# A change to a kernel

A Trainium2 kernel in Tile for eight cores. Each change is traced through the code before it is run; then its result is given, and at the end why.

## The inputs

From the reference program:

~~~python
D_MODEL = 1024
BATCH = 1
SEQ = 512
DEPTH = 2
GRID_W = 64
CTX_LEN = 256
HEAD_DIM = 64
MIX_WIDTH = D_MODEL
NA_WIDTH = MIX_WIDTH // 4
NA_HEADS = NA_WIDTH // HEAD_DIM
NA_WIN_ROWS = 8
NA_WIN_COLS = 16
SSD_WIDTH = MIX_WIDTH // 2
SSD_HEADDIM = 64
SSD_HEADS = SSD_WIDTH // SSD_HEADDIM
SSD_GROUPS = 2
SSD_HEADS_PER_GROUP = SSD_HEADS // SSD_GROUPS
SSD_STATE = 128
SSD_CONV = 5
SSD_CHUNK = 128
SSD_CONV_CH = SSD_WIDTH + 2 * SSD_GROUPS * SSD_STATE
GQA_WIDTH = MIX_WIDTH - NA_WIDTH - SSD_WIDTH
GQA_Q_HEADS = GQA_WIDTH // HEAD_DIM
GQA_KV_HEADS = GQA_Q_HEADS // 2
GQA_REP = GQA_Q_HEADS // GQA_KV_HEADS
Q_BLOCK = 128
ROPE_THETA = 10000.0
ROPE_PAIRS = HEAD_DIM // 4
NA_IN = 3 * NA_WIDTH
SSD_IN = SSD_WIDTH + SSD_CONV_CH + 2 * SSD_HEADS
GQA_IN = GQA_WIDTH + 2 * GQA_KV_HEADS * HEAD_DIM
IN_WIDTH = NA_IN + SSD_IN + GQA_IN
FFN_HIDDEN = -(-(8 * D_MODEL) // (3 * 256)) * 256
EPS = 1e-6
kernel_name = 'hybrid_na_ssd_gqa_dit_block'
~~~

The reference program's inputs, by name, type and shape, before any split over the cores:

~~~text
x: bfloat16 [1, 512, 1024]
c: bfloat16 [1, 1024]
ctx: bfloat16 [1, 256, 1024]
c_ctx: bfloat16 [1024]
mod_w: bfloat16 [2, 1024, 6144]
mod_b: bfloat16 [2, 6144]
norm_attn_w: bfloat16 [2, 1024]
norm_ffn_w: bfloat16 [2, 1024]
w_in: bfloat16 [2, 1024, 2832]
na_rpb: bfloat16 [2, 4, 15, 31]
ssd_conv_w: bfloat16 [2, 5, 1024]
ssd_conv_b: bfloat16 [2, 1024]
ssd_dt_bias: bfloat16 [2, 2, 8]
ssd_a_log: bfloat16 [2, 2, 8]
ssd_d: bfloat16 [2, 8]
ssd_norm_w: bfloat16 [2, 512]
q_norm_w: bfloat16 [2, 64]
k_norm_w: bfloat16 [2, 64]
w_out: bfloat16 [2, 1024, 1024]
ffn_w_gate: bfloat16 [2, 1024, 2816]
ffn_w_up: bfloat16 [2, 1024, 2816]
ffn_w_down: bfloat16 [2, 2816, 1024]
final_norm_w: bfloat16 [1024]
~~~

## The kernel

This version passes the check below. Parts that the changes do not touch are left out, as marked.

~~~python
import math
import numpy as np
import ml_dtypes
from contextlib import ExitStack
import concourse.bass as bass
from concourse import mybir
A = mybir.AluOpType
F = mybir.ActivationFunctionType
AX = mybir.AxisListType
BF = mybir.dt.bfloat16
F32 = mybir.dt.float32
EPS = 1e-6
# ... lines 13 to 29 left out
def _tables():
    i = np.arange(128)
    ident = np.eye(128)
# ... lines 33 to 38 left out
    cs = np.clip(c - 8, 0, 48)
# ... lines 40 to 54 left out
def kernel(tc, ins, outs):
# ... lines 56 to 61 left out
    V, S, T, G = nc.vector, nc.scalar, nc.tensor, nc.gpsimd
# ... lines 63 to 67 left out
    with ExitStack() as es:
        one = es.enter_context(tc.sbuf_pool(name="one", bufs=1))
        two = es.enter_context(tc.sbuf_pool(name="two", bufs=2))
        pb1 = es.enter_context(tc.psum_pool(name="pb1", bufs=4))
        pb2 = es.enter_context(tc.psum_pool(name="pb2", bufs=2))
        def sb(shape, dt=BF, name=None, pool=one, tag=None):
            return pool.tile(shape, dt, name=name, tag=tag or name)
        def ps1(n=512, dt=F32):
            return pb1.tile([128, n], dt, name="p1", tag="p1")
        def ps2(n=1024, dt=F32):
            return pb2.tile([128, n], dt, name="p2", tag="p2")
        cur = {"p": None, "ops": []}
        def nosync(a, b):
            tc.add_manual_dep(a.ins, b.ins.name, mybir.DependencyInfo(mybir.DependencyClass.NoSync, mybir.DependencyReason.DATA), reason="table order")
        anchor = {"V": None, "T": None}
        def late(ins_, eng="V"):
            if anchor[eng] is not None:
                nosync(ins_, anchor[eng])
            return ins_
# ... lines 87 to 91 left out
        def act(out, in_, func, **kw):
            ins_ = S.activation(out=out, in_=in_, func=func, **kw)
            if cur["p"] is not None:
                nosync(ins_, cur["p"])
            cur["ops"].append(ins_)
            return ins_
        spq = []
        def ld(o, i, q=None):
            if q is not None:
                return q.dma_start(out=o, in_=i)
            d = nc.sync.dma_start(out=o, in_=i)
            if spq:
                nosync(d, spq[-1])
            spq.append(d)
            return d
        tbf = sb([128, 832], name="tbf")
        ident = tbf[:, 0:128]
# ... lines 109 to 112 left out
        smb = sb([82, 128], name="smb")
        G.memset(smb[:], 0.0)
        modw = [sb([128, 8, 768], name="modw0", tag="modw")]
        mw0 = ins["mod_w"][0].rearrange("(k p) n -> p k n", p=128)
        xinh = [sb([128, 3, 1024], name=f"xin{hf}", tag=f"fp{hf}") for hf in range(2)]
        ld(sma[0:8, :], ins["c"][0, :].rearrange("(k p) -> k p", p=128))
        ld(sma[8:16, :], ins["c_ctx"].rearrange("(k p) -> k p", p=128))
        ld(tbf[:, 0:128], bfs_d[:, 0:128])
        for k in (0, 4):
            ld(modw[0][:, k:k + 4, :], mw0[:, k:k + 4, bass.ds(pid * 768, 768)])
        ld(sma[16:32, :], ins["norm_attn_w"].rearrange("l (k p) -> (l k) p", p=128))
        ld(sma[32:38, :], ins["mod_b"][0][bass.ds(pid * 768, 768)].rearrange("(i p) -> i p", p=128))
        for hf in range(2):
            ld(xinh[hf][:, 0:2, :], ins["x"][0, hf * 256:(hf + 1) * 256, :].rearrange("(t p) d -> p t d", p=128))
            ld(xinh[hf][:, 2, :], ins["ctx"][0, hf * 128:(hf + 1) * 128, :])
        def load_small():
            ld(tbf[:, 128:832], bfs_d[:, 128:832])
# ... lines 130 to 139 stand in the diff
                ld(pad[:, 64:95], ins["na_rpb"][l][bass.ds(hd, 1)].rearrange("h a b -> (h a) b"))
                padd = nc.dram_tensor(f"rpadd{l}", [15 * 160], BF)
                ld(padd[:].rearrange("(a b) -> a b", b=160), pad[:])
                pads.append(padd)
        pads = []
        def transposed(src, n, name, dt):
            p = ps1(n, BF)
            T.transpose(p[:, 0:n], src[:], ident[0:n, 0:n])
# ... lines 148 to 155 left out
        def load_win(l, poke=None):
# ... lines 157 to 159 left out
            src = ins["w_in"][l].rearrange("(k p) n -> p k n", p=128)
            for dst, off, n in (
# ... lines 162 to 164 left out
                ld(w[:, :, dst:dst + n], src[:, :, bass.ds(off, n)])
            ld(w[:, :, WT + 128:WT + 144], src[:, :, 2304:2320])
            win.append(w)
        def load_par(l):
            p = {}
            sp = sb([128, 40], name=f"sp{l}")
            ld(sp[:, 0:16], ins["ssd_dt_bias"][l].rearrange("d h -> (d h)").partition_broadcast(128))
            ld(sp[:, 16:32], ins["ssd_a_log"][l].rearrange("d h -> (d h)").partition_broadcast(128))
            ld(sp[:, 32:40], ins["ssd_d"][l].partition_broadcast(128))
            qkw = sb([128, 3, 64], name=f"qkw{l}")
            ld(qkw[:, 0], ins["q_norm_w"][l].partition_broadcast(128))
            ld(qkw[:, 1], ins["k_norm_w"][l].partition_broadcast(128))
            padd = pads[l]
            nb = sb([128, 15, 64], name=f"nb{l}", tag="nb")
            G.memset(nb[64:, 0, :], 0.0)
            base = padd[:]
            src = bass.AP(base.tensor, 16, [[1, 64], [160, 15], [1, 64]])
            ld(nb[0:64, :, :], src)
            src = bass.AP(base.tensor, 16, [[1, 64], [160, 14], [1, 64]])
            ld(nb[64:128, 1:15, :], src)
            p["raw"] = (sp, qkw, nb)
            par.append(p)
        def prep_par(l):
            p = par[l]
            diag = sb([128, 3, 5, 128], name=f"diag{l}", tag="diag")
            for j in range(3):
                for k in range(5):
                    lo = 64 if j == 2 else 0
                    late(V.tensor_scalar(out=diag[lo:, j, k, lo:], in0=ident[lo:, lo:], scalar1=cwall[lo:, j, l * 5 + k:l * 5 + k + 1], scalar2=None, op0=A.mult))
            p["cb"], p["diag"] = cwall[:, :, 10 + l:11 + l], diag
        def prep_rest(l):
            p = par[l]
            sp, qkw, nb = p["raw"]
            spo = sb([128, 5], F32, name=f"spo{l}")
# ... lines 199 to 206 stand in the diff
            late(V.tensor_copy(out=qkf[:, 1], in_=qkw[:, 1]))
            late(V.tensor_copy(out=qkf[:, 2], in_=qkw[:, 1]))
            p["qk"] = qkf
        def prep_rope(l):
# ... lines 211 to 214 left out
            V.tensor_tensor(out=cw_[:], in0=cost[:], in1=qkf[:].unsqueeze(2).to_broadcast([128, 3, 2, 64]), op=A.mult)
            for g_ in range(3):
                for b_ in range(2):
                    w_ = qkf[:, g_].rearrange("p (a b c) -> p a b c", a=2, b=2)[:, :, 1 - b_, :].unsqueeze(1).to_broadcast([128, 2, 2, 16])
# ... lines 219 to 221 left out
        def prep_bias(l):
# ... lines 223 to 225 left out
            for a, b in ((0, 8), (8, 15)):
                pf = ps1()
                n_ = (b - a) * 64
                late(T.matmul(pf[:, 0:n_], lhsT=flip, rhs=nb[:, a:b, :].rearrange("p e w -> p (e w)"), start=True, stop=True), "T")
                V.tensor_tensor(out=nb[:, a:b, :], in0=pf[:, 0:n_].rearrange("p (e w) -> p e w", w=64), in1=namask.unsqueeze(1).to_broadcast([128, b - a, 64]), op=A.add)
# ... lines 231 to 235 left out
            def second():
                for kt in range(4):
                    pt = ps1(256, BF)
                    for i in range(2):
                        T.transpose(pt[:, i * 128:(i + 1) * 128], nbm[:, i, kt * 128:(kt + 1) * 128], ident)
                    S.activation(out=nbmT[:, kt, :], in_=pt[:, 0:256], func=F.Copy)
            return second
        def load_ffn(l, poke=None):
# ... lines 244 to 250 stand in the diff
            g_, u_, d_ = sb([128, 8, 352], name=f"wg{l}", tag="wg"), sb([128, 8, 352], name=f"wu{l}", tag="wu"), sb([128, 3, 1024], name=f"wd{l}", tag="wd")
            ld(g_[:], ins["ffn_w_gate"][l].rearrange("(k p) n -> p k n", p=128))
            ld(u_[:], ins["ffn_w_up"][l].rearrange("(k p) n -> p k n", p=128))
            ld(d_[:, 0:2, :], ins["ffn_w_down"][l][0:256].rearrange("(k p) n -> p k n", p=128))
            ld(d_[0:96, 2, :], ins["ffn_w_down"][l][256:352])
# ... lines 256 to 262 stand in the diff
        V.memset(onesb[:], 1.0)
        xres = sb([128, 2, 384], F32, name="xres")
        upad = sb([128, 3, 776], name="upad")
        for a, b in ((0, 2), (514, 518), (774, 776)):
            G.memset(upad[:, :, a:b], 0.0)
        vall = sb([128, 6, 2, 65], name="vall")
        G.memset(vall[:, :, :, 64:65], 1.0)
# ... lines 270 to 273 left out
        def load_rope():
            for t_, d_ in ((cost, cos_d), (sint, sin_d)):
                ld(t_[:, 0], d_[bass.ds(half * 256, 256), :].rearrange("(t p) d -> p t d", p=128))
                for g_ in range(2):
                    ld(t_[:, 1 + g_], d_[g_ * 256:(g_ + 1) * 256, :].rearrange("(t p) d -> p t d", p=128))
        def wsetup():
# ... lines 280 to 286 stand in the diff
        cwall = snw2 = None
        table(SILT)
        csil = sb([128, 8, 2], F32, name="csil")
        act(out=csil[:], in_=smat[:, 0:16].rearrange("p (c k) -> p k c", c=2), func=F.Silu)
        sc4 = sb([128, 8, 4], name="sc4")
        V.tensor_copy(out=sc4[:, :, 0:2], in_=csil[:])
        V.tensor_tensor(out=sc4[:, :, 2:4], in0=csil[:], in1=sc4[:, :, 0:2], op=A.subtract)
        def gather(pairs, body):
            with tc.collective(replica_groups=GROUP, shared_outs=[d for d, _ in pairs], sems=len(pairs)) as cc:
                def send(i, **kw):
                    d, s = pairs[i]
                    kw = kw or dict(repeat="R p f -> S p R f")
                    n = cc.remote_dma_broadcast_einops(d, s, remote_sem=cc.sems[i], **kw)
                    cc.wait_inc(cc.sems[i], n, acquire=[d])
                return body(send)
        mods = []
        def modulation_mm(l):
            ps = ps1()
            for i in range(6):
                for k in range(8):
                    T.matmul(ps[:, i * 4:(i + 1) * 4], lhsT=modw[l][:, k, i * 128:(i + 1) * 128], rhs=sc4[:, k, :], start=(k == 0), stop=(k == 7))
            pv = ps[:, 0:24].rearrange("p (i c) -> p i c", c=4)
            mt = sb([128, 6, 2], F32, name=f"mt{l}")
            V.tensor_tensor(out=mt[:], in0=pv[:, :, 0:2], in1=modb[l].unsqueeze(2).to_broadcast([128, 6, 2]), op=A.add)
            V.tensor_tensor(out=mt[:], in0=mt[:], in1=pv[:, :, 2:4], op=A.add)
            return mt
        def modulation(l, mt):
            m = {}
            nown = sb([128, 2], F32, name=f"nown{l}")
            if l == 0:
                mg = sb([128, 8, 12], F32, name=f"mg{l}")
                gather([(mg[:], mt[:].rearrange("p i c -> p (i c)"))], lambda send: send(0))
# ... lines 319 to 321 left out
                V.scalar_tensor_tensor(out=t[:], in0=mv[:, 8:16, :], scalar=1.0, in1=nrma[:, l, :].unsqueeze(2).to_broadcast([128, 8, 2]), op0=A.add, op1=A.mult)
# ... lines 323 to 325 left out
            else:
                own = mt
                sg1 = sb([128, 8, 2], F32, name="sg1")
                gather([(sg1[:], mt[:, 3, :])], lambda send: send(0))
# ... lines 330 to 333 left out
            def own_scale():
                V.tensor_copy(out=nown[:, 0:1], in_=nrma[:, l, bass.ds(pid, 1)])
                V.tensor_copy(out=nown[:, 1:2], in_=nrmf[:, l, bass.ds(pid, 1)])
                for j in range(2):
                    V.tensor_scalar(out=og[:, j, :], in0=own[:, 1 + 3 * j, :], scalar1=1.0, scalar2=nown[:, j:j + 1], op0=A.add, op1=A.mult)
# ... lines 339 to 341 left out
                own_scale()
            m["os"] = (own[:, 0, :], own[:, 3, :])
            m["gate"] = (own[:, 2, :], own[:, 5, :])
# ... lines 345 to 359 stand in the diff
            yy = sb([128, 8], F32, name="rqy", pool=two)
            t_ = sb([128, 8], F32, name="rqt", pool=two)
            x_, y_, t_ = xx[:, 0:n], yy[:, 0:n], t_[:, 0:n]
# ... lines 363 to 369 stand in the diff
                V.tensor_tensor(out=t_, in0=y_, in1=y_, op=A.mult)
                V.scalar_tensor_tensor(out=t_, in0=t_, scalar=-0.5, in1=x_, op0=A.mult, op1=A.mult)
                V.scalar_tensor_tensor(out=o_, in0=t_, scalar=1.5, in1=y_, op0=A.add, op1=A.mult)
# ... lines 373 to 376 left out
        for hf in range(2):
            for j in range(3):
                t = hf * 3 + j
                if t != 1:
                    sq = sb([128, 1024], name="sqx", tag="fr0")
                    act(out=sq[:], in_=xinh[hf][:, j, :], func=F.Square, accum_out=ss[:, t:t + 1])
# ... lines 383 to 394 stand in the diff
                for j in range(3):
                    T.matmul(pt[:, j * 128:(j + 1) * 128], lhsT=xinh[hf][:, j, k * 128:(k + 1) * 128], rhs=dgs[hf][:, j, :], start=True, stop=True)
                for lo, hi, c in ((0, 256, 0), (256, 384, 1)):
                    if (c == 0 and k % 8 != 3) or (k % 8 == 3 and c == 1):
                        act(out=hB[hf][:, k, lo:hi], in_=pt[:, lo:hi], func=F.Identity, scale=mods[0]["g"][:, k, c:c + 1], bias=mods[0]["sh"][:, k, c:c + 1])
                    else:
                        anchor["V"] = V.tensor_scalar(out=hB[hf][:, k, lo:hi], in0=pt[:, lo:hi], scalar1=mods[0]["g"][:, k, c:c + 1], scalar2=mods[0]["sh"][:, k, c:c + 1], op0=A.mult, op1=A.add)
        def load_misc():
            for hf in range(2):
                pt = ps1(384, BF)
                for j in range(3):
                    T.transpose(pt[:, j * 128:(j + 1) * 128], xown[:, hf * 3 + j, :], ident)
                V.tensor_copy(out=xres[:, hf, :], in_=pt[:, :])
            load_ffn(0)
            modw.append(sb([128, 8, 768], name="modw1", tag="modw"))
            mw1 = ins["mod_w"][1].rearrange("(k p) n -> p k n", p=128)
            for i in range(6):
                ld(modw[1][:, :, i * 128:(i + 1) * 128], mw1[:, :, bass.ds(pid * 128 + i * 1024, 128)])
        def warm(n):
            p = ps1()
            for i in range(n):
                T.matmul(p[:, 0:512].rearrange("p (a b) -> p a b", a=4), lhsT=ident, rhs=ident.unsqueeze(1).to_broadcast([128, 4, 128]), start=True, stop=True)
        def chunks_of(hf):
            return (hf * 2, hf * 2 + 1, 4 + hf)
        def rsq(dst, src, scale):
            act(out=dst, in_=src, func=F.Ln, scale=scale, bias=epst[0:src.shape[0], 0:1])
            act(out=dst, in_=dst, func=F.Exp, scale=-0.5)
        def bcast_rows(rcol, n):
            p = ps1()
            for j in range(n):
                T.matmul(p[:, j * 128:(j + 1) * 128], lhsT=rcol[:, j:j + 1].to_broadcast([128, 128]), rhs=ident, start=True, stop=True)
            o = sb([128, 384], name="rb", pool=two)
            S.activation(out=o[:, 0:n * 128], in_=p[:, 0:n * 128], func=F.Copy)
            return o
        def send_stats(hf, nt, dst):
            sq = sb([128, 384], name="sq2", pool=two)
            act(out=sq[:, 0:nt], in_=xres[:, hf, 0:nt], func=F.Square)
            def later():
                p = ps1()
                for j in range(nt // 128):
                    T.matmul(p[:, j:j + 1], lhsT=sq[:, j * 128:(j + 1) * 128], rhs=onesb[:, 0:1], start=True, stop=True)
                V.tensor_scalar(out=dst[:], in0=p[:, 0:nt // 128], scalar1=1.0 / 1024, scalar2=EPS / 8, op0=A.mult, op1=A.add)
            return later
        def row_scale(nt, st):
            nj = nt // 128
            tot = sb([128, 3], F32, name="tot", pool=two)
            V.tensor_reduce(out=tot[:, 0:nj], in_=st[:].rearrange("p r t -> p t r"), axis=AX.X, op=A.add)
            rc = sb([128, 3], name="rc", pool=two)
            rsq_v(rc[:, 0:nj], tot[:, 0:nj], nj)
            return rc
        def rows_of(rc, nt):
            p = ps1()
            for j in range(nt // 128):
                T.matmul(p[:, j * 128:(j + 1) * 128], lhsT=rc[:, j:j + 1].to_broadcast([128, 128]), rhs=ident, start=True, stop=True)
            return p
        def make_h(hf, nt, rc, g, sh, dst):
            p = rows_of(rc, nt)
            xn = sb([128, 384], F32, name="xn", pool=two)
            for lo, hi, c in ((0, 256, 0), (256, 384, 1)):
# ... lines 454 to 468 stand in the diff
        G.memset(kna_[64:65, :], 1.0)
# ... lines 470 to 476 stand in the diff
            nt = 256 if l == 1 else 384
            out_ = []
            def sbsc(mid):
                n = dict(sb=384, sc=nt)
                p = ps2()
                for k in range(8):
                    for j, nm in enumerate(("sb", "sc")):
                        T.matmul(p[:, j * 512:j * 512 + n[nm]], lhsT=W[:, k, WC[nm]:WC[nm] + 128], rhs=h[:, k, 0:n[nm]], start=(k == 0), stop=(k == 7))
                    mid(k)
                for j, nm in enumerate(("sb", "sc")):
                    cm_out(nm, n[nm], p[:, j * 512:j * 512 + 512])
            def cm(nm):
                n = nt if nm == "sc" else 384
                p = ps1()
                for k in range(8):
                    T.matmul(p[:, 0:n], lhsT=W[:, k, WC[nm]:WC[nm] + 128], rhs=h[:, k, 0:n], start=(k == 0), stop=(k == 7))
                cm_out(nm, n, p)
            def cm_out(nm, n, p):
                if nm == "kq":
# ... lines 496 to 498 left out
                else:
                    j = ("sb", "sc", "zx").index(nm)
                    lo = 64 if nm == "zx" else 0
                    V.tensor_copy(out=upad[lo:, j, 2 + hf * 256:2 + (hf + 1) * 256], in_=p[lo:, 0:256])
# ... lines 503 to 509 stand in the diff
                p = ps1()
                for k in range(8):
                    anchor["T"] = T.matmul(p[:, 0:WTN], lhsT=h[:, k, j * 128:(j + 1) * 128], rhs=W[:, k, WT:WT + WTN], start=(k == 0), stop=(k == 7))
                S.activation(out=vall[:, ci, :, 0:64], in_=p[:, 0:128].rearrange("p (b d) -> p b d", b=2), func=F.Copy)
                anchor["V"] = V.tensor_copy(out=dtr[:, :, ci:ci + 1], in_=p[:, 128:144].rearrange("p (d h) -> p d h", d=2)[:, :, bass.ds(pid, 1)])
                S.activation(out=qgr[:, t, :], in_=p[:, 144:208], func=F.Copy)
                S.activation(out=qk9[:, 3 + t, :], in_=p[:, 208:272], func=F.Copy)
            return dict([("sbsc", sbsc)] + [(nm, lambda nm=nm: cm(nm)) for nm in ("sb", "sc", "zx", "kq")] + [(f"t{j}", lambda j=j: tm(j)) for j in range(3)])
        es.enter_context(tc.manual_schedule(engines={mybir.EngineType.PE}))
        for l in range(2):
            last = l == 1
            m = mods[l]
            P = par[l]
            nt = 256 if last else 384
            nq = 2 if last else 3
            nch = 4 if last else 6
            if l == 0:
                mx_in = gemm_tiles()
                warm(8)
# ... lines 529 to 534 stand in the diff
                wsetup()
                m["own_scale"]()
                prep_par(0)
                load_misc()
            qall, kna, qgr, qk9, sz, dtr = mx_in
            qna = sb([65, 384], name="qna")
            qg = sb([65, 384], name="qg")
            GU = ((0, 128), (1, 128), (2, 96))
            def conv(j):
                lo = 64 if j == 2 else 0
                o = sb([128, 768], name=f"cT{j}")
                p = ps2()
                nctx = 0 if (last and j == 1) else 256
                for k in range(5):
                    T.matmul(p[lo:, 0:512], lhsT=P["diag"][lo:, j, k, lo:], rhs=upad[lo:, j, k:k + 512], start=(k == 0), stop=(k == 4))
                if nctx:
                    for k in range(5):
                        T.matmul(p[lo:, 512:768], lhsT=P["diag"][lo:, j, k, lo:], rhs=upad[lo:, j, 516 + k:516 + k + 256], start=(k == 0), stop=(k == 4))
                act(out=o[lo:, 0:512 + nctx], in_=p[lo:, 0:512 + nctx], func=F.Silu, bias=P["cb"][lo:, j, :])
                return o
            def dt_chain():
                v = sb([128, 2, 6], F32, name="v")
                V.tensor_tensor(out=v[:], in0=dtr[:], in1=P["dtb"].unsqueeze(2).to_broadcast([128, 2, 6]), op=A.add)
                av = sb([128, 2, 6], F32, name="av")
                V.scalar_tensor_tensor(out=av[:], in0=v[:], scalar=-1.0, in1=v[:], op0=A.mult, op1=A.max)
                act(out=av[:], in_=av[:], func=F.Exp, scale=-1.0)
                act(out=av[:], in_=av[:], func=F.Ln, bias=1.0)
                dt = sb([128, 2, 6], F32, name="dt")
                V.scalar_tensor_tensor(out=dt[:], in0=v[:], scalar=0.0, in1=av[:], op0=A.max, op1=A.add)
                aexp = sb([128, 2], F32, name="aexp")
                act(out=aexp[:], in_=P["alog"], func=F.Exp)
                dta = sb([128, 2, 6], F32, name="dta")
                V.scalar_tensor_tensor(out=dta[:], in0=dt[:], scalar=-1.0, in1=aexp[:].unsqueeze(2).to_broadcast([128, 2, 6]), op0=A.mult, op1=A.mult)
# ... lines 568 to 593 left out
            def tok_x(xsT, te):
# ... lines 595 to 597 left out
                xtok = sb([128, 6, 64], name="xtok")
# ... lines 599 to 604 left out
            def decay(d, dhl):
                tri = trif if d == 0 else trib
                pa = ps2()
# ... lines 608 to 613 left out
            def decay_mask(d, nac):
                msk = maskf if d == 0 else maskb
                pa = dps[d]
                for ci in range(nch):
                    T.matmul(pa[:, ci * 128:(ci + 1) * 128], lhsT=ident, rhs=msk, start=False, stop=True, skip_group_check=True)
                x_ = sb([128, 6, 128], name=f"ee{d}")
                for ci in range(nch):
                    act(out=x_[:, ci, :], in_=pa[:, ci * 128:(ci + 1) * 128], func=F.Exp, bias=nac[:, d * 6 + ci:d * 6 + ci + 1])
                ee[d] = x_
            def states(te, btok, xw):
                pst = ps2()
                for ci in range(6):
                    T.matmul(pst[:, ci * 128:(ci + 1) * 128], lhsT=btok[:, ci * 128:(ci + 1) * 128], rhs=xw[:, ci].rearrange("p d c -> p (d c)"), start=True, stop=True)
                for d, order in ((0, (4, 5, 0, 1, 2, 3)), (1, (5, 4, 3, 2, 1, 0))):
                    for a, b in zip(order[:-1], order[1:]):
                        src = pst[:, a * 128 + d * 64:a * 128 + d * 64 + 64]
                        if a == order[0]:
                            V.tensor_copy(out=hall[:, d, b, :], in_=src)
                        else:
                            V.scalar_tensor_tensor(out=hall[:, d, b, :], in0=hall[:, d, a, :], scalar=te[:, 12 + d * 6 + a:13 + d * 6 + a], in1=src, op0=A.mult, op1=A.add)
                hb = sb([128, 2, 6, 64], name="hb")
                V.tensor_copy(out=hb[:], in_=hall[:])
                return hb
            def decay_sum():
                f_ = lambda t: t[:].rearrange("p c n -> p (c n)")[:, 0:nch * 128]
                V.tensor_tensor(out=f_(ee[0]), in0=f_(ee[0]), in1=f_(ee[1]), op=A.add)
            def intra(bT, cTt):
                n_ = nch * 128
                pg = ps2()
                for ci in range(nch):
                    s_ = slice(ci * 128, (ci + 1) * 128)
                    T.matmul(pg[:, s_], lhsT=bT[:, s_], rhs=cTt[:, s_], start=True, stop=True)
                wT = sb([128, 6, 128], name="wT")
                f_ = lambda t: t[:].rearrange("p c n -> p (c n)")[:, 0:n_]
                V.tensor_tensor(out=f_(wT), in0=f_(ee[0]), in1=pg[:, 0:n_], op=A.mult)
                return wT
            def c_scaled(cTt):
                n_ = nch * 128
                cs = []
                for d in range(2):
                    c_ = sb([128, 768], name=f"cs{d}")
                    V.tensor_tensor(out=c_[:, 0:n_], in0=cTt[:, 0:n_], in1=eb[d][:, 0:n_], op=A.mult)
# ... lines 656 to 677 stand in the diff
                S.activation(out=qsq[:], in_=qk9[:], func=F.Square)
                r9 = sb([128, 9], F32, name="r9")
                V.tensor_reduce(out=r9[:], in_=qsq[:], axis=AX.X, op=A.add)
                rsq(r9[:], r9[:], 1.0 / 64)
                V.tensor_tensor(out=qk9[:], in0=qk9[:], in1=r9[:].unsqueeze(2).to_broadcast([128, 9, 64]), op=A.mult)
                q33 = qk9[:].rearrange("p (g t) d -> p g t d", g=3)
                qkb = sb([128, 9, 64], name="qkb")
                qb33 = qkb[:].rearrange("p (g t) d -> p g t d", g=3)
                cw_, sw_ = P["rope"]
                V.tensor_tensor(out=qb33[:, :, 2, :], in0=q33[:, :, 2, :], in1=P["qk"][:], op=A.mult)
                rt = sb([128, 3, 2, 64], F32, name="rt", tag="fr1")
                for g_ in range(3):
                    src = q33[:, g_, 0:2, :].rearrange("p t (a b c) -> p (t a) b c", a=2, b=2)
                    dst = rt[:, g_].rearrange("p t (a b c) -> p (t a) b c", a=2, b=2)
                    sn = sw_[:, g_].rearrange("p t (a b c) -> p (t a) b c", a=2, b=2)
                    for b_ in range(2):
                        V.tensor_tensor(out=dst[:, :, b_, :], in0=src[:, :, 1 - b_, :], in1=sn[:, :, b_, :], op=A.mult)
                V.tensor_tensor(out=q33[:, :, 0:2, :], in0=q33[:, :, 0:2, :], in1=cw_[:], op=A.mult)
                V.tensor_tensor(out=qb33[:, :, 0:2, :], in0=q33[:, :, 0:2, :], in1=rt[:], op=A.add)
                return qkb
            def gqa_tr(qkb):
                pt = ps1(384, BF)
                for t in range(nq):
                    T.transpose(pt[0:64, t * 128:(t + 1) * 128], qkb[:, t, :], ident)
                V.tensor_copy(out=qg[0:64, 0:nt], in_=pt[0:64, 0:nt])
                pt = ps1(768, BF)
                for t in range(6):
                    ci = chunks_of(t // 3)[t % 3]
                    T.transpose(pt[0:64, ci * 128:(ci + 1) * 128], qkb[:, 3 + t, :], ident)
                S.activation(out=kg[0:64, :], in_=pt[0:64, 0:768], func=F.Copy)
            mxs = {}
            def max_of(br, i, q_, k_):
# ... lines 710 to 713 left out
                p = ps1()
# ... lines 715 to 725 left out
            def max_row(br, q_):
                nm = sb([128, 3], name=f"nm{br}")
# ... lines 728 to 761 left out
            def shift_consts():
                cst = sb([128, 3, 2, 2], F32, name="cst")
                shl = sb([128, 8, 4], name="shl")
                V.tensor_copy(out=shl[:, :, 0:2], in_=m["shf"])
                V.tensor_tensor(out=shl[:, :, 2:4], in0=m["shf"], in1=shl[:, :, 0:2], op=A.subtract)
                p = ps1()
                for i, w_ in GU:
                    for j, ww in enumerate((wg[l], wu[l])):
                        o_ = (i * 2 + j) * 4
                        for k in range(8):
                            T.matmul(p[0:w_, o_:o_ + 4], lhsT=ww[:, k, i * 128:i * 128 + w_], rhs=shl[:, k, :], start=(k == 0), stop=(k == 7))
                for i, w_ in GU:
                    pv = p[0:w_, i * 8:i * 8 + 8].rearrange("p (j c) -> p j c", c=4)
                    V.tensor_copy(out=cst[0:w_, i], in_=pv[:, :, 0:2])
                    V.tensor_tensor(out=cst[0:w_, i], in0=cst[0:w_, i], in1=pv[:, :, 2:4], op=A.add)
                return cst
            y1 = sb([128, 8, nt], name="y1", tag="fp0")
            y3 = sb([128, 8, 2 * nt // 128], F32, name="y3")
# ... lines 780 to 789 left out
            V.tensor_copy(out=qk9[:, 0:3, :], in_=qgr[:, bass.ds(half * 3, 3), :])
            g1["kq"]()
# ... lines 792 to 808 left out
            if l == 0:
                load_win(1)
                load_par(1)
# ... lines 812 to 822 left out
            xsT = conv(2)
            table(EXPT)
            btok = tok_b(bT)
            cs = c_scaled(cTt)
# ... lines 827 to 833 stand in the diff
                max_of(1, 2, qg, kg)
            r2 = max_row(1, qg)
            pT0 = exps(0, qna, kna)
            hb = states(te, btok, xw)
            r2()
# ... lines 839 to 845 stand in the diff
            njj = 2 * nt // 128
            rcy = sb([128, 6], name="rcy")
            yatT = sb([128, nt], name="yatT")
            cst = []
            def body(send):
# ... lines 851 to 853 left out
                pt = ps1(384, BF)
                for i in range(nq):
                    T.transpose(pt[:, i * 128:(i + 1) * 128], yatt[:, i, :], ident)
                V.tensor_copy(out=yatT[:], in_=pt[:, 0:nt])
                send(2)
# ... lines 859 to 865 stand in the diff
                        V.scalar_tensor_tensor(out=xres[:, hf, lo:hi], in0=delta[:, lo:hi], scalar=m["gate"][gi][:, c:c + 1], in1=xres[:, hf, lo:hi], op0=A.mult, op1=A.add)
            nj = nt // 128
            aT = sb([128, 2, 3, 384], name="aT")
            hA = [sb([128, 8, nt], name=f"hA{hf}") for hf in range(2)]
            hAs = [sb([128, nt], name=f"hAs{hf}") for hf in range(2)]
            stA = [sb([128, nj], F32, name=f"stA{hf}") for hf in range(2)]
            stAg = [sb([128, 8, nj], F32, name=f"stAg{hf}") for hf in range(2)]
# ... lines 873 to 879 left out
            if not last:
                hB = [sb([128, 8, 384], name=f"hB{hf}") for hf in range(2)]
                hBs = [sb([128, 384], name=f"hBs{hf}") for hf in range(2)]
                stB = [sb([128, nj], F32, name=f"stB{hf}") for hf in range(2)]
                stBg = [sb([128, 8, nj], F32, name=f"stBg{hf}") for hf in range(2)]
# ... lines 885 to 899 left out
            def body(send_i):
# ... lines 901 to 916 left out
                def gu(hf, i, w_, mid=None):
                    gu_out(hf, i, w_, gu_mm(hf, i, w_, mid))
# ... lines 919 to 929 left out
                            anchor["V"] = V.scalar_tensor_tensor(out=aT[0:w_, hf, i, lo:hi], in0=tu[0:w_, lo:hi], scalar=cst[0][0:w_, i, 1, c:c + 1], in1=sg[0:w_, lo:hi], op0=A.add, op1=A.mult)
                def down(hf, mid=None):
                    for f in range(8):
                        pd = ps1()
                        for i, w_ in GU:
                            T.matmul(pd[:, 0:nt], lhsT=wd[l][0:w_, i, f * 128:(f + 1) * 128], rhs=aT[0:w_, hf, i, 0:nt], start=(i == 0), stop=(i == 2))
                        if f % 2:
                            S.activation(out=fp[hf][:, f, :], in_=pd[:, 0:nt], func=F.Copy)
                        else:
                            V.tensor_copy(out=fp[hf][:, f, :], in_=pd[:, 0:nt])
                        if mid and f == 4:
                            mid()
                    send(f"fr{hf}", rearrange="R p S f -> S p R f")
                def reduce_ffn(hf):
                    pr = ps1()
                    for r in range(8):
                        T.matmul(pr[:, 0:nt], lhsT=ident, rhs=fr[hf][:, r, :], start=(r == 0), stop=(r == 7))
                    residual(hf, pr, 1)
                    if not last:
                        fin = send_stats(hf, nt, stB[hf])
                        def fin2():
                            fin()
                            send(f"stB{hf}")
                        return fin2
                    else:
                        xw_ = sb([128, 256], name="xwf", pool=two)
                        V.tensor_scalar(out=xw_[:], in0=xres[:, hf, 0:256], scalar1=fw[:, 0:1], scalar2=None, op0=A.mult)
                        pt = ps1(256, BF)
                        for j in range(2):
                            T.transpose(pt[:, j * 128:(j + 1) * 128], xw_[:, j * 128:(j + 1) * 128], ident)
                        V.tensor_copy(out=fo[hf][:], in_=pt[:, 0:256].rearrange("p (j f) -> p j f", j=2))
                        send(f"fo{hf}")
                        fin = send_stats(hf, nt, fst[hf])
                        def fin2():
                            fin()
                            send(f"fst{hf}")
                        return fin2
                def next_h(hf):
                    rc = row_scale(nt, stBg[hf])
                    def fin():
                        make_h(hf, nt, rc, mods[1]["og"][:, 0, :], mods[1]["os"][0], hBs[hf])
# ... lines 971 to 982 stand in the diff
                    dl = sb([128, 384], F32, name="dl", pool=two)
                    V.tensor_tensor(out=dl[:, 0:nt], in0=pa[:, 0:nt], in1=rby[hf][:, 0:nt], op=A.mult)
                    residual(hf, dl, 0)
                fins = []
                for hf in range(2):
                    pb = ps1()
                    for h in range(4):
                        T.matmul(pb[:, 0:nt], lhsT=wo2[:, h, :], rhs=y1[:, 2 * h + hf, :], start=(h == 0), stop=(h == 3))
                    residual(hf, pb, 0)
                    for lo, hi, c in ((0, 256, 0), (256, 384, 1)):
                        if hi <= nt:
# ... lines 994 to 1003 stand in the diff
                gu_out(0, *GU[0], pg0)
                gu_out(0, *GU[1], pg1)
                gu(0, *GU[2])
                down(0)
                mid_rows(1)
                if not last:
                    prep_par(1)
                    prep_rest(1)
# ... lines 1012 to 1031 stand in the diff
                else:
                    down(1)
                    reduce_ffn(1)()
            gather(list(prs.values()), body)
            if last:
                for hf in range(2):
                    tot = sb([128, 2], F32, name="totf", pool=two)
                    V.tensor_reduce(out=tot[:], in_=fsg[hf][:].rearrange("p r t -> p t r"), axis=AX.X, op=A.add)
# ... lines 1040 to 1045 left out
~~~

## The check

Each version is built for the chip and then run in the instruction-level simulator with its race detector on. The run must end, and the outputs must be finite and agree with the reference within bounds. A version can fail by a data race, a semaphore race, a deadlock, NaN or inf, wrong values, a read of memory that it has not written, or a refusal by the build. The simulator fills memory that was never written with NaN and refuses most reads of bytes that still belong to an earlier tile. Tile gives a tile its slot at its first write; tiles of one tag take their slots in the order in which the code first writes them, while other ready work may be reordered; a deadlock over slots is found when the kernel is built.

## Change 1, to the kernel above

~~~diff
--- before.py
+++ after.py
@@ -130,10 +130,12 @@
             for j, off, lo, n in ((0, grp * 128 + 512, 0, 128), (1, grp * 128 + 768, 0, 128), (2, pid * 64, 64, 64)):
                 ld(smb[j * 12:j * 12 + 10, lo:lo + n], ins["ssd_conv_w"][:, :, bass.ds(off, n)].rearrange("l k p -> (l k) p"))
                 ld(smb[j * 12 + 10:j * 12 + 12, lo:lo + n], ins["ssd_conv_b"][:, bass.ds(off, n)])
-            ld(smb[36:52, 0:64], ins["ssd_norm_w"].rearrange("l (r p) -> (l r) p", p=64))
+            for a in range(2):
+                ld(smb[36:52, a * 64:a * 64 + 64], ins["ssd_norm_w"].rearrange("l (r p) -> (l r) p", p=64))
             ld(smb[52:68, :], ins["norm_ffn_w"].rearrange("l (k p) -> (l k) p", p=128))
             ld(smb[68:76, :], ins["final_norm_w"].rearrange("(k p) -> k p", p=128))
             ld(smb[76:82, :], ins["mod_b"][1].rearrange("(i r p) -> i r p", p=128, r=8)[:, bass.ds(pid, 1), :].rearrange("i r p -> (i r) p"))
+        def load_pads():
             for l in range(2):
                 pad = sb([15, 160], name=f"rpad{l}")
                 G.memset(pad[:], 0.0)
@@ -199,8 +201,8 @@
             late(V.tensor_copy(out=spo[:], in_=sp[:, :].rearrange("p (j h) -> p j h", h=8)[:, :, bass.ds(pid, 1)].rearrange("p j h -> p (j h)")))
             p["dtb"] = spo[:, 0:2]
             p["alog"] = spo[:, 2:4]
-            dd = sb([128, 64], name=f"dd{l}")
-            V.tensor_scalar(out=dd[64:, :], in0=ident[64:, 64:], scalar1=spo[64:, 4:5], scalar2=None, op0=A.mult)
+            dd = sb([128, 128], name=f"dd{l}")
+            V.tensor_scalar(out=dd[:], in0=ident, scalar1=spo[:, 4:5], scalar2=None, op0=A.mult)
             p["dd"] = dd
             qkf = sb([128, 3, 64], F32, name=f"qkf{l}")
             late(V.tensor_scalar(out=qkf[:, 0], in0=qkw[:, 0], scalar1=0.125, scalar2=None, op0=A.mult))
@@ -244,7 +246,8 @@
             wo = sb([128, 8, 128], name=f"wo{l}", tag="wo")
             if poke is not None:
                 V.tensor_copy(out=wo[0:64, 0:1, 0:2], in_=poke)
-            ld(wo[0:64, :, :], ins["w_out"][l][256:768, :].rearrange("(r p) n -> p r n", p=64))
+            for a in range(2):
+                ld(wo[a * 64:a * 64 + 64, :, :], ins["w_out"][l][256:768, :].rearrange("(r p) n -> p r n", p=64))
             wo2 = sb([128, 4, 128], name=f"wo2{l}", tag="wo2")
             ld(wo2[0:64, :, :], ins["w_out"][l][768:1024, :].rearrange("(r p) n -> p r n", p=64))
             ld(wo2[64:128, :, :], ins["w_out"][l][0:256, :].rearrange("(r p) n -> p r n", p=64))
@@ -256,7 +259,7 @@
             wout.append((wo, wo2, snw2[:, l, :])); wg.append(g_); wu.append(u_); wd.append(d_)
         def prep_ffn(l):
             wo, wo2, snw = wout[l]
-            late(V.tensor_tensor(out=wo[0:64], in0=wo[0:64], in1=snw.unsqueeze(2).to_broadcast([64, 8, 128]), op=A.mult))
+            late(V.tensor_tensor(out=wo[:], in0=wo[:], in1=snw.unsqueeze(2).to_broadcast([128, 8, 128]), op=A.mult))
         epst = sb([128, 1], F32, name="epst")
         V.memset(epst[:], EPS)
         onesb = sb([128, 128], name="onesb")
@@ -280,7 +283,7 @@
             nonlocal cwall, snw2, nrmf, fnw
             smbt = transposed(smb, 82, "smbt", F32)
             cwall = smbt[:, 0:36].rearrange("p (j k) -> p j k", k=12)
-            snw2 = smbt[0:64, 36:52].rearrange("p (l r) -> p l r", r=8)
+            snw2 = smbt[:, 36:52].rearrange("p (l r) -> p l r", r=8)
             nrmf = smbt[:, 52:68].rearrange("p (v k) -> p v k", k=8)
             fnw = smbt[:, 68:76]
             modb[1] = smbt[:, 76:82]
@@ -345,15 +348,16 @@
             mods.append(m)
         mt0 = modulation_mm(0)
         load_win(0, poke=mt0[:, 0, :])
-        load_small()
-        load_par(0)
-        load_rope()
         xown = sb([128, 6, 128], name="xown", tag="hA0")
         for hf in range(2):
             ld(xown[:, hf * 3:hf * 3 + 2, :], ins["x"][0, hf * 256:(hf + 1) * 256, bass.ds(pid * 128, 128)].rearrange("(t p) d -> p t d", p=128))
             ld(xown[:, hf * 3 + 2, :], ins["ctx"][0, hf * 128:(hf + 1) * 128, bass.ds(pid * 128, 128)])
         tf = sb([128, 384], F32, name="tf")
         ld(tf[:], f32s_d[:, :])
+        load_small()
+        load_rope()
+        load_pads()
+        load_par(0)
         modulation(0, mt0)
         def rsq_v(dst, src, n, scale=None):
             xx = sb([128, 8], F32, name="rqx", pool=two)
@@ -363,7 +367,7 @@
             if scale is None:
                 x_ = src
             else:
-                V.tensor_scalar(out=x_, in0=src, scalar1=scale, scalar2=EPS, op0=A.mult, op1=A.add)
+                late(V.tensor_scalar(out=x_, in0=src, scalar1=scale, scalar2=EPS, op0=A.mult, op1=A.add))
             V.tensor_scalar(out=y_.bitcast(mybir.dt.int32), in0=x_.bitcast(mybir.dt.int32), scalar1=-0.5, scalar2=1597463007.0, op0=A.mult, op1=A.add)
             for it in range(2):
                 o_ = dst if it == 1 else y_
@@ -383,12 +387,14 @@
                 else:
                     sq = sb([128, 1024], name="sqy", tag="fr1")
                     V.scalar_tensor_tensor(out=sq[:], in0=xinh[hf][:, j, :], scalar=1.0, in1=xinh[hf][:, j, :], op0=A.mult, op1=A.mult, accum_out=ss[:, t:t + 1])
+        def scales0(hf):
             sl = slice(hf * 3, hf * 3 + 3)
             rsq_v(r0[:, sl], ss[:, sl], 3, 1.0 / 1024)
             dg = sb([128, 3, 128], name="dg", pool=two)
             for j in range(3):
                 V.tensor_scalar(out=dg[:, j, :], in0=ident, scalar1=r0[:, hf * 3 + j:hf * 3 + j + 1], scalar2=None, op0=A.mult)
             dgs.append(dg)
+        scales0(0)
         def norm0(hf, ks):
             for k in ks:
                 pt = ps1(384)
@@ -454,15 +460,16 @@
                 if hi <= nt:
                     V.scalar_tensor_tensor(out=xn[:, lo:hi], in0=xres[:, hf, lo:hi], scalar=g[:, c:c + 1], in1=p[:, lo:hi], op0=A.mult, op1=A.mult)
                     act(out=dst[:, lo:hi], in_=xn[:, lo:hi], func=F.Identity, bias=sh[:, c:c + 1])
-        def stats(src, np_, nj, name):
-            sq = sb([128, 768], name="sqs")
-            V.tensor_tensor(out=sq[0:np_, 0:nj * 128], in0=src, in1=src, op=A.mult)
-            o = sb([128, nj], F32, name=name)
+        def stats(src, nj, name):
+            sq = sb([128, 384], name="sqs")
+            V.tensor_tensor(out=sq[:, 0:nj * 128], in0=src, in1=src, op=A.mult)
+            o = sb([128, 2 * nj], F32, name=name)
             def second():
-              p = ps1()
-              for j in range(nj):
-                T.matmul(p[:, j:j + 1], lhsT=sq[0:np_, j * 128:(j + 1) * 128], rhs=onesb[0:np_, 0:1], start=True, stop=True)
-              V.tensor_copy(out=o[:], in_=p[:, 0:nj])
+                p = ps1()
+                for j in range(nj):
+                    for hf in range(2):
+                        T.matmul(p[:, hf * nj + j:hf * nj + j + 1], lhsT=sq[hf * 64:hf * 64 + 64, j * 128:(j + 1) * 128], rhs=onesb[hf * 64:hf * 64 + 64, 0:1], start=True, stop=True)
+                V.tensor_copy(out=o[:], in_=p[:, 0:2 * nj])
             return o, second
         kna_ = sb([65, 768], name="kna")
         kg = sb([65, 768], name="kg")
@@ -470,7 +477,7 @@
         G.memset(kg[64:65, :], 1.0)
         def gemm_tiles():
             return (sb([64, 2, 384], name="qall"), kna_, sb([128, 6, 64], F32, name="qgr"),
-                    sb([128, 9, 64], F32, name="qk9"), sb([64, 2, 384], name="sz"), sb([128, 2, 6], F32, name="dtr"))
+                    sb([128, 9, 64], F32, name="qk9"), sb([128, 384], name="sz"), sb([128, 2, 6], F32, name="dtr"))
         def gemm(l, hf, h, tiles):
             qall, kna, qgr, qk9, sz, dtr = tiles
             W = win[l]
@@ -503,7 +510,7 @@
                     if n == 384:
                         S.activation(out=upad[lo:, j, 518 + hf * 128:518 + (hf + 1) * 128], in_=p[lo:, 256:384], func=F.Copy)
                     if nm == "zx":
-                        act(out=sz[:, hf, 0:nt], in_=p[0:64, 0:nt], func=F.Silu)
+                        act(out=sz[hf * 64:hf * 64 + 64, 0:nt], in_=p[0:64, 0:nt], func=F.Silu)
             def tm(j):
                 ci = chunks_of(hf)[j]
                 t = hf * 3 + j
@@ -529,6 +536,7 @@
                 norm0(0, range(4))
                 g0 = gemm(0, 0, hB[0], mx_in)
                 g0["sbsc"](lambda k: norm0(0, (k + 4,)) if k < 4 else None)
+                scales0(1)
                 for i_, nm in enumerate(("zx", "kq", "t0", "t1", "t2")):
                     norm0(1, (2 * i_, 2 * i_ + 1) if i_ < 4 else ())
                     g0[nm]()
@@ -656,22 +664,22 @@
                     cs.append(c_)
                 return cs
             def ssd_y(xsT, xtok, wT, hb, cs):
-                py = ps2()
+                py = ps1()
+                def at(ci):
+                    hf, col = (ci // 2, ci % 2) if ci < 4 else (ci - 4, 2)
+                    return py[hf * 64:hf * 64 + 64, col * 128:(col + 1) * 128]
                 sl_ = [slice(ci * 128, (ci + 1) * 128) for ci in range(nch)]
-                for ci in range(nch):
-                    T.matmul(py[0:64, sl_[ci]], lhsT=P["dd"][64:, :], rhs=xsT[64:, sl_[ci]], start=(ci % 4 == 0), stop=False, skip_group_check=True)
-                for ci in range(nch):
-                    terms = [(xtok[:, ci, :], wT[:, ci, :])]
-                    if ci != 4:
-                        terms.append((hb[:, 0, ci, :], cs[0][:, sl_[ci]]))
-                    if ci != 5:
-                        terms.append((hb[:, 1, ci, :], cs[1][:, sl_[ci]]))
-                    for i, (a, b) in enumerate(terms):
-                        T.matmul(py[0:64, sl_[ci]], lhsT=a, rhs=b, start=False, stop=(i == len(terms) - 1), skip_group_check=True)
-                ysd = sb([64, 2, nt], name="ysd")
-                anchor["V"] = V.tensor_tensor(out=ysd[:, :, 0:256], in0=py[0:64, 0:512].rearrange("p (h n) -> p h n", h=2), in1=sz[0:64, :, 0:256], op=A.mult)
-                if not last:
-                    V.tensor_tensor(out=ysd[:, :, 256:384], in0=py[0:64, 512:768].rearrange("p (h n) -> p h n", h=2), in1=sz[0:64, :, 256:384], op=A.mult)
+                order = (0, 2, 1, 3, 4, 5)[0:nch]
+                for ci in order:
+                    T.matmul(at(ci), lhsT=xtok[:, ci, :], rhs=P["dd"][:], start=(ci in (0, 2)), stop=False, skip_group_check=True)
+                for ci in order:
+                    T.matmul(at(ci), lhsT=xtok[:, ci, :], rhs=wT[:, ci, :], start=False, stop=False, skip_group_check=True)
+                for d, none in ((0, 4), (1, 5)):
+                    for ci in order:
+                        if ci != none:
+                            T.matmul(at(ci), lhsT=hb[:, d, ci, :], rhs=cs[d][:, sl_[ci]], start=False, stop=(d == 1 or ci == 5), skip_group_check=True)
+                ysd = sb([128, nt], name="ysd")
+                anchor["V"] = V.tensor_tensor(out=ysd[:], in0=py[:, 0:nt], in1=sz[:, 0:nt], op=A.mult)
                 return ysd
             def gqa_prep():
                 qsq = sb([128, 9, 64], F32, name="qsq", tag="aT")
@@ -827,7 +835,7 @@
             max_of(1, 1, qg, kg)
             if l == 0:
                 modulation(1, modulation_mm(1))
-            y2 = sb([64, 8, 2 * nt], name="y2", tag="modw")
+            y2 = sb([128, 8, nt], name="y2", tag="modw")
             wT = intra(bT, cTt)
             xtok, xw = tok_x(xsT, te)
             if nq == 3:
@@ -839,7 +847,7 @@
             ysd = ssd_y(xsT, xtok, wT, hb, cs)
             pT1 = exps(1, qg, kg)
             values(0, 0, pT0)
-            yst, st2 = stats(ysd[:].rearrange("p h n -> p (h n)"), 64, 2 * nt // 128, "yst")
+            yst, st2 = stats(ysd[:], nt // 128, "yst")
             st2()
             prep_ffn(l)
             wo, wo2, _ = wout[l]
@@ -859,7 +867,7 @@
                 tot = sb([128, 6], F32, name="toty")
                 V.tensor_reduce(out=tot[:, 0:njj], in_=y3[:].rearrange("p r t -> p t r"), axis=AX.X, op=A.add)
                 rsq_v(rcy[:, 0:njj], tot[:, 0:njj], njj, 1.0 / 512)
-            gather([(y2[:], ysd[:].rearrange("p h n -> p (h n)")), (y3[:], yst[:]), (y1[:], yatT[:])], body)
+            gather([(y2[:], ysd[:]), (y3[:], yst[:]), (y1[:], yatT[:])], body)
             def residual(hf, delta, gi):
                 for lo, hi, c in ((0, 256, 0), (256, 384, 1)):
                     if hi <= nt:
@@ -971,12 +979,11 @@
                         send(f"hB{hf}")
                     return fin
                 table(SILT)
-                pas = []
-                for hf in range(2):
-                    pa = ps1()
-                    for r in range(8):
-                        T.matmul(pa[:, 0:nt], lhsT=wo[0:64, r, :], rhs=y2[:, r, hf * nt:(hf + 1) * nt], start=(r == 0), stop=(r == 7))
-                    pas.append(pa)
+                pas = [ps1(), ps1()]
+                for r in range(8):
+                    for hf in range(2):
+                        o_ = slice(hf * 64, hf * 64 + 64)
+                        T.matmul(pas[hf][:, 0:nt], lhsT=wo[o_, r, :], rhs=y2[o_, r, :], start=(r == 0), stop=(r == 7))
                 rby = [bcast_rows(rcy[:, hf * nj:(hf + 1) * nj], nj) for hf in range(2)]
                 for hf in range(2):
                     pa = pas[hf]
@@ -994,10 +1001,11 @@
                             act(out=hAs[hf][:, lo:hi], in_=xres[:, hf, lo:hi], func=F.Copy, scale=m["og"][:, 1, c:c + 1])
                     send(f"hA{hf}")
                     fins.append(send_stats(hf, nt, stA[hf]))
+                cst.append(shift_consts())
                 for hf in range(2):
                     fins[hf]()
                     send(f"stA{hf}")
-                cst.append(shift_consts())
+                warm(6)
                 pg0 = gu_mm(0, *GU[0])
                 pg1 = gu_mm(0, *GU[1])
                 mid_rows(0)
@@ -1012,20 +1020,23 @@
                     prep_rope(1)
                     b2 = prep_bias(1)
                 gu(1, *GU[0])
-                gu(1, *GU[1])
                 if not last:
                     b2()
-                f1 = reduce_ffn(0)
-                gu(1, *GU[2], mid=f1)
+                f1 = []
+                gu(1, *GU[1], mid=lambda: f1.append(reduce_ffn(0)))
+                f1[0]()
+                gu(1, *GU[2])
                 if not last:
                     f2 = next_h(0)
                     down(1, mid=f2)
                     g0 = gemm(1, 0, hB[0], mx_in)
-                    for nm in ("t0", "t1", "t2", "kq"):
+                    for nm in ("t0", "t1"):
                         g0[nm]()
                     f1 = reduce_ffn(1)
+                    g0["t2"]()
+                    f1()
+                    g0["kq"]()
                     g0["sb"]()
-                    f1()
                     g0["sc"]()
                     g0["zx"]()
                     next_h(1)()
~~~

### Trace

1. Hunks in order.
- `smb[36:52]` is loaded twice, columns 0:64 and 64:128. The pad code becomes `load_pads`.
- `dd` becomes [128,128].
- `wo` is loaded on both partition halves, and `prep_ffn` scales all 128 partitions with a 128-partition `snw2`.
- Load order: `xown` and `tf` first, then `load_small`, `load_rope`, `load_pads`, `load_par(0)`.
- `rsq_v`'s first op gains `late`. The scale code becomes `scales0(hf)`.
- `stats` works on a 128-partition `sq`, with two K=64 matmuls per column block into one `p`.
- `sz` becomes [128,384], with half `hf` on partitions hf*64.
- `ssd_y` moves from `ps2` to one `ps1` bank.
- `y2` becomes [128,8,nt], and the gather sources follow.
- `pas` becomes two banks fed by K=64 halves.
- `shift_consts` moves ahead of `fins`, and `warm(6)` is added.
- `reduce_ffn` and the layer-1 gemm parts are reordered.

2. Is `snw2` complete? Row 36+l*8+r of `smb` now holds the 64 weights twice. After `transposed(smb, 82, ...)`, partitions 0..63 and 64..127 of column 36+l*8+r are equal. `wo[64:128]` receives the same `(r p) n -> p r n` rows as `wo[0:64]`. The product in `prep_ffn` therefore reads written bytes on all 128 partitions. `load_ffn(0)` runs in `load_misc`, after `wsetup()` has set `snw2`. Closed by that call order.

3. Does `load_par(0)` find its pad? It reads `pads[l]`, which `load_pads()` fills for l=0 and 1 on the line before it. `pads = []` stands ahead of both calls. `load_small` still brings the rest of `tbf` and `smb` ahead of `wsetup()`. Closed.

4. Scales. `scales0(0)` appends `dgs[0]`, and `norm0(0, range(4))` reads it. `scales0(1)` comes after `sbsc` and ahead of the first `norm0(1, (0, 1))`, which reads `dgs[1]`. All six `ss` columns are filled by the preceding loop. The new `late` points at an earlier VectorE op (a `norm0` op for `scales0(1)`), and for `scales0(0)` no printed line has set an anchor yet. The edge runs backwards in the code, as the data dependencies do, so it makes no cycle with them.

5. `sz`: `act(out=sz[hf*64:hf*64+64, 0:nt], in_=p[0:64, 0:nt], ...)` for hf=1 reads PSUM partitions 0..63 and writes SBUF partitions 64..127. Each is one dim-0 range starting on a quadrant. Both halves are written before `ysd` reads `sz[:, 0:nt]`. No fault follows.

6. `ssd_y`, l=0: the order is 0,2,1,3,4,5. `at(0)` is partitions 0:64, columns 0:128; `at(2)` is 64:128, 0:128; `at(1)` is 0:64, 128:256; `at(3)` is 64:128, 128:256; `at(4)` and `at(5)` are columns 256:384 of the two halves. `start` on ci=0 clears the bits of quadrants 0 and 1 of the bank, and on ci=2 those of quadrants 2 and 3. The Trainium skill's PSUM page says the zero region is the bank by the quadrants written, so neither clear reaches the other half. The first D term of chunks 1,3,4,5 finds clear bits and overwrites. Later terms add. `stop` falls on d=1, or on ci=5 at d=0, which is each chunk's last term. With nch=4 the order is (0,2,1,3).

7. Is the D term still D·x? Now `xtok[:, ci, :]` (K=128 tokens, M=64) meets `dd` = D·I, giving D times `xtok` transposed. That holds if `xtok` carries no dt. The lines of `tok_x` are left out, but `xtok` is [128,6,64] with no direction axis, while `dt` is [128,2,6]; one `xtok` multiplies the sum of `ee[0]` and `ee[1]`. A per-direction dt cannot sit in it. The value stands.

8. Are these matmuls different row tiles? All have K=128 and differ only in column tile (0 or 64). The PSUM page lets different column tiles write disjoint partitions of one bank at once. Closed.

9. `stats`, nt=384, nj=3. The trips are j=0,hf=0: `sq[0:64, 0:128]` by `onesb[0:64, 0:1]` into `p[:, 0:1]`; then j=0,hf=1: `sq[64:128, 0:128]` by `onesb[64:128, 0:1]` into `p[:, 3:4]`; j=1 gives columns 1 and 4; the last trip gives columns 2 and 5. Numerically, column hf*nj+j holds that half's sum, which fits `rcy[:, hf * nj:(hf + 1) * nj]`. Every matmul has `start=True`; clearing bits keeps data and nothing accumulates.

10. The same trips by row tile: K=64 at start partition 0 is row tile 0, and at start partition 64 it is row tile 64. Both have M=128, so both write all four quadrants of the single bank behind `p`. Consecutive instructions alternate row groups, a pattern in which TensorE can run them together. Does anything order them? They write disjoint columns, and both are TensorE, so there is queue order only. The Trainium skill's PSUM page says different row tiles may not access one PSUM bank at the same time and that software must keep them apart; it reports a collision from four columns up and silently wrong sums at one or two, and each matmul here writes one column. No wait stands between hf=0 and hf=1, and both go into one `ps1()` tile. This is a PSUM bank conflict inside `st2()`, in layer 0 and again in layer 1.

11. Did the old code have this shape? Old `stats` used `sq[0:np_]` with np_=64, always row tile 0. Old `ssd_y` had one K=64 group and then K=128 ones. The alternation is new.

12. `pas`: hf=0 reads `wo[0:64]`, `y2[0:64]` into bank `pas[0]`; hf=1 reads partitions 64:128 into `pas[1]`. The row tiles alternate, but the banks differ, as two live tiles do. Each accumulates over r=0..7. First writes come as `pas[0]`, `pas[1]`, the order of the code. No conflict here.

13. Gathers: `y2` [128,8,nt] from `ysd` [128,nt] has the form of `y1` from `yatT`. `y3` has 2*nt//128 columns and `yst` has 2*nj, which is 6 for layer 0 and 4 for layer 1. Shapes match.

14. Tail order: `shift_consts()` takes one `ps1`, read out by VectorE, and waits for no peer's send of this gather. `warm(6)` takes one that nobody reads. `gu(1, *GU[1], mid=...)` appends `fin2`, and `f1[0]()` runs after it; the line in `gu_mm` that calls `mid` is left out. `reduce_ffn(0)` needs `fr0`, sent by every core in `down(0)` earlier. In layer 0, `reduce_ffn(1)` follows `down(1)`, and its `f1()` runs before `next_h(1)`. No cycle shows. SBUF shrinks in `sz`, `ysd`, `sqs` and `y2`; `dd` adds 128 bytes per layer.

15. Weighing: data placement, flags, shapes and slots hold. The one fault found is the pair of row tiles sharing one bank in `stats`, with nothing but queue order between them, on every schedule because TensorE order is as written. The remaining doubt is whether the race detector models TensorE against itself. The forecast is a reported PSUM bank conflict; if it is not modelled, the version should pass.

Verdict before the run: it fails with a data race (chance of passing: 38 in 100).

### Result

The version failed with a data race.

~~~text
concourse.bass_interp.WorkerRaceCondition: Worker process crashed during simulation: 1 (exit code 1), 2 (exit code 1), 3 (exit code 1), 4 (exit code 1), 5 (exit code 1), 6 (exit code 1), 7 (exit code 1), 8 (exit code 1)
Worker 1 raised bass_rust.PsumBankConflict: PSUM bank conflict (core 0): PE WRITE(p1_1152) and the earlier PE WRITE(p1_1152) both use PSUM bank 0, partitions 0-31, and nothing orders them: the earlier instruction is PE instruction #907 and engine PE is only synchronized with PE instructions through #873. PSUM collision: two Tensor Engine matmuls from different row tiles (stationary operands at SBUF partitions 0 and 64, tiling mode 64x128) write the same PSUM bank quadrant (partitions 0-127 and 0-127) without ordering. The PE array runs different row tiles of one tiling mode concurrently; on tr [cut]
Prior Instruction I-1153 :  PE Matmult wait:S[Activation_88]>=90 out=[dt.float32@p1_1152_set:[[512, 128], [1, 1]]] in=[dt.bfloat16@onesb_137_set:[[128, 64], [1, 1]], dt.bfloat16@sqs_1149_set:[[384, 64], [1, 128]]] start_tensor_calc=True stop_tensor_calc=True tile_size=(64, 128) tile_position=(0, 0) ldweights=False  layer=timed_kernel
Current Instruction I-1154 :  PE Matmult out=[dt.float32@p1_1152_set+3:[[512, 128], [1, 1]]] in=[dt.bfloat16@onesb_137_set+8192:[[128, 64], [1, 1]], dt.bfloat16@sqs_1149_set+24576:[[384, 64], [1, 128]]] start_tensor_calc=True stop_tensor_calc=True tile_size=(64, 128) tile_position=(64, 0) ldweights=False  layer=timed_kernel
Prior Instruction Traceback:
File "kernel.py", line 851, in kernel
st2()
File "kernel.py", line 471, in second
T.matmul(p[:, hf * nj + j:hf * nj + j + 1], lhsT=sq[hf * 64:hf * 64 + 64, j * 128:(j + 1) * 128], rhs=onesb[hf * 64:hf * 64 + 64, 0:1], start=True, stop=True)
~~~

## Trying a fix

Step 10 found this fault. I-1153 and I-1154 are its first two trips: row tiles 0 and 64, columns 0 and 3 of `p1_1152`. A repair must give each row tile its own PSUM tile. The alternating `pas` matmuls already have that, as step 12 holds.

~~~diff
--- before.py
+++ after.py
@@ -466,9 +466,9 @@
             o = sb([128, 2 * nj], F32, name=name)
             def second():
-                p = ps1()
-                for j in range(nj):
-                    for hf in range(2):
-                        T.matmul(p[:, hf * nj + j:hf * nj + j + 1], lhsT=sq[hf * 64:hf * 64 + 64, j * 128:(j + 1) * 128], rhs=onesb[hf * 64:hf * 64 + 64, 0:1], start=True, stop=True)
-                V.tensor_copy(out=o[:], in_=p[:, 0:2 * nj])
+                for hf in range(2):
+                    p = ps1()
+                    for j in range(nj):
+                        T.matmul(p[:, j:j + 1], lhsT=sq[hf * 64:hf * 64 + 64, j * 128:(j + 1) * 128], rhs=onesb[hf * 64:hf * 64 + 64, 0:1], start=True, stop=True)
+                    V.tensor_copy(out=o[:, hf * nj:(hf + 1) * nj], in_=p[:, 0:nj])
             return o, second
         kna_ = sb([65, 768], name="kna")
~~~

Each half now fills its own tile, so row tiles 0 and 64 write different banks; if a slot were reused, its first write would wait for the VectorE copy. The columns of `o` stay at `hf * nj + j`. One more `ps1` slot of four is taken, and both tiles are read out at once, so a slot deadlock is unlikely. The larger risk is a second fault in the later reordering, such as `fr` or `mid`, that this race hid. Chance of passing: 82 in 100.

The patched version passed the check.

The run confirms that no detected race remains and that the reordered tail passes with it; it was not run on a chip. The patch cures the fault: each half fills its own PSUM tile. It gives up the alternation of the halves per `j`. "A repair must give each row tile its own PSUM tile" is too strong: a semaphore wait between the row tiles would also do.

## Why change 1 failed

The rule is in the message and in the Trainium skill's PSUM page: different row tiles may not write one bank at the same time, and software must order them. Before the change, `np_` was 64 and every matmul of `stats` used one row tile, for which queue order is enough. A chip can give silently wrong sums here, at one column per matmul (not run on a chip here).

The trace in hindsight. The forecast was right, and step 10 decided it; step 9's columns match the message.

One remark in step 14 is false, though nothing turned on it: `y2` carries `tag="modw"`, and a tag's slot is sized to its largest tile, here the [128, 8, 768] `modw` tiles, so the smaller `y2` saves no SBUF.

Step 7 rested on the left-out body of `tok_x`, and step 14 on the unprinted place where `gu_mm` calls `mid`. Step 15's doubt, whether the detector checks TensorE against itself, is settled: it does. The patched version keeps the D term through `xtok` and the `mid` call, so its pass closes both doubts for the simulator. It also keeps the alternating row tiles of `pas`, where the two separate banks are one way to satisfy the rule.

To carry over. When matmuls use different row tiles of one tiling mode, such as K=64 halves at partitions 0 and 64, check that no two row tiles write the same PSUM bank and quadrant without a wait, even at disjoint columns.
